# A change to a kernel

A Trainium2 kernel in Tile. Each change is traced through the code before it is run; then its result is given, and at the end why.

## The inputs

From the reference program:

~~~python
D_MODEL = 2048
BATCH = 1
SEQ = 256
DEPTH = 1
HG_HEADS = 8
HG_KDIM = 128
HG_VDIM = 128
HG_QF = HG_HEADS * HG_KDIM
HG_WIDTH = HG_HEADS * HG_VDIM
HG_CHUNK = 64
AT_HEADS = 16
AT_KV_HEADS = 2
AT_HEAD_DIM = 64
AT_GROUP = AT_HEADS // AT_KV_HEADS
AT_WIDTH = AT_HEADS * AT_HEAD_DIM
AT_KV_WIDTH = AT_KV_HEADS * AT_HEAD_DIM
WINDOW = 128
BLOCK = 128
D_FF = 4 * D_MODEL
EPS = 1e-6
SPLIT_SIZES = (HG_QF, HG_QF, HG_WIDTH, HG_WIDTH, AT_WIDTH, AT_KV_WIDTH, AT_KV_WIDTH, D_MODEL, D_MODEL)
D_IN = sum(SPLIT_SIZES)
kernel_name = "hybrid_hgrn2_swa_sink_gated"
_drawn_inputs = setup_inputs
def setup_inputs(seed: int = 0) -> dict:
    key = jax.random.key(seed)
    ks = jax.random.split(key, 14)
    f32 = jnp.float32
    L = DEPTH
    return {
        "x": jax.random.normal(ks[0], (BATCH, SEQ, D_MODEL), f32),
        "norm_mix": 1.0 + 0.1 * jax.random.normal(ks[1], (L, D_MODEL), f32),
        "w_in": jax.random.normal(ks[2], (L, D_MODEL, D_IN), f32) * D_MODEL ** -0.5,
        "lb_logits": 0.5 * jax.random.normal(ks[3], (L, HG_QF), f32),
        "hg_norm": 1.0 + 0.1 * jax.random.normal(ks[4], (L, HG_VDIM), f32),
        "q_norm": 1.0 + 0.1 * jax.random.normal(ks[5], (L, AT_HEAD_DIM), f32),
        "k_norm": 1.0 + 0.1 * jax.random.normal(ks[6], (L, AT_HEAD_DIM), f32),
        "sinks": 0.5 * jax.random.normal(ks[7], (L, AT_HEADS), f32),
        "w_hg_out": jax.random.normal(ks[8], (L, HG_WIDTH, D_MODEL), f32) * HG_WIDTH ** -0.5,
        "w_at_out": jax.random.normal(ks[9], (L, AT_WIDTH, D_MODEL), f32) * AT_WIDTH ** -0.5,
        "w_out": jax.random.normal(ks[10], (L, D_MODEL, D_MODEL), f32) * D_MODEL ** -0.5,
        "norm_ffn": 1.0 + 0.1 * jax.random.normal(ks[11], (L, D_MODEL), f32),
        "w_up": jax.random.normal(ks[12], (L, D_MODEL, D_FF), f32) * D_MODEL ** -0.5,
        "w_down": jax.random.normal(ks[13], (L, D_FF, D_MODEL), f32) * (0.5 * D_FF ** -0.5),
    }
def setup_inputs(seed=0):
    import zlib
    import numpy as np
    out = dict(_drawn_inputs(seed))
    spreads = {}
    factors = {'q_norm': 3.847, 'k_norm': 3.766, 'sinks': 36.931}
    for name, (base, spread) in spreads.items():
        noise = np.random.default_rng([zlib.crc32(name.encode()), seed]).standard_normal(out[name].shape)
        drawn = base * np.exp(spread * noise) if base else spread * noise
        out[name] = __import__('jax').numpy.asarray(drawn.astype(out[name].dtype))
    for name, factor in factors.items():
        out[name] = (out[name] * factor).astype(out[name].dtype)
    return out
~~~

## The kernel

This version passes the check below.

~~~python
import math
from contextlib import ExitStack
import numpy as np
import concourse.bass as bass
import concourse.tile as tile
from concourse import mybir
from concourse._compat import with_exitstack
F32 = mybir.dt.float32
F32R = mybir.dt.float32r
I32 = mybir.dt.int32
AF = mybir.ActivationFunctionType
ALU = mybir.AluOpType
AX = mybir.AxisListType
PSUM = bass.MemoryType.PSUM
P = 128
T = 256
D = 2048
KT = D // P
EPS = 1e-6
HG_HEADS = 8
AT_HEADS = 16
CHUNK = 64
D_FF = 8192
LN2 = math.log(2.0)
N_IN = 74
N_UP = D_FF // P
N_DOWN = 2 * KT * 2
C_ID, C_DIST, C_MASK = 0, 128, 512
R_ONES, R_BLK = 0, 128
C_W = 640
R_W = 256
P_NM, P_NF, P_LB, P_HGN, P_QN, P_KN, P_SINK = 0, 16, 32, 40, 41, 42, 43
P_W = 59
@with_exitstack
def trunk_kernel(
    ctx: ExitStack,
    tc: tile.TileContext,
    x: bass.AP,
    par: bass.AP,
    cst: bass.AP,
    csr: bass.AP,
    w_in: bass.AP,
    w_mix: bass.AP,
    w_out: bass.AP,
    w_up: bass.AP,
    w_down: bass.AP,
    out: bass.AP,
):
    nc = tc.nc
    ctx.enter_context(tc.manual_schedule())
    base = ctx.enter_context(tc.tile_pool(name="base", bufs=1))
    raws = ctx.enter_context(tc.tile_pool(name="raws", bufs=4))
    split = ctx.enter_context(tc.tile_pool(name="split", bufs=3))
    ev = ctx.enter_context(tc.tile_pool(name="ev", bufs=2))
    psm = ctx.enter_context(tc.tile_pool(name="psm", bufs=4, space=PSUM))
    pss = ctx.enter_context(tc.tile_pool(name="pss", bufs=4, space=PSUM))
    chunks = (
        [w_in[i] for i in range(N_IN)]
        + [w_mix[i] for i in range(KT)]
        + [w_out[i] for i in range(KT)]
        + [w_up[i] for i in range(N_UP // 2)]
        + [w_down[i] for i in range(N_DOWN // 2)]
        + [w_up[i] for i in range(N_UP // 2, N_UP)]
        + [w_down[i] for i in range(N_DOWN // 2, N_DOWN)]
    )
    S_MIX = N_IN
    S_OUT = S_MIX + KT
    S_FF = S_OUT + KT
    S_END = len(chunks)
    AHEAD = 3
    N_START = 4
    T_START = 10
    START_LEAD = 4
    params = base.tile([P, P_W], F32, name="params")
    consts = base.tile([P, C_W], F32, name="consts")
    cr = base.tile([P, R_W], F32R, name="cr")
    rstd = base.tile([P, T], F32, name="rstd")
    lb = base.tile([P, HG_HEADS], F32, name="lb")
    omlb = base.tile([P, HG_HEADS], F32, name="omlb")
    kn8 = base.tile([P, 1], F32, name="kn8")
    ident = consts[:, C_ID : C_ID + P]
    ones = cr[:, R_ONES : R_ONES + P]
    blk64 = cr[:, R_BLK : R_BLK + P]
    dist = consts[:, C_DIST : C_DIST + 384]
    mask = consts[:, C_MASK : C_MASK + P].bitcast(I32)
    hgn = params[:, P_HGN : P_HGN + 1]
    qng = params[:, P_QN : P_QN + 1]
    kng = params[:, P_KN : P_KN + 1]
    raw_of, hi_of, lo_of = {}, {}, {}
    def load(i):
        if i < S_END:
            raw_of[i] = raws.tile([P, KT, P], F32, tag="raw", name=f"raw{i}")
            nc.sync.dma_start(raw_of[i], chunks[i])
    def split_hi(h):
        i, q = divmod(h, 2)
        if N_START <= i < S_END:
            hi = hi_of[h] = split.tile([P, 8, P], F32R, tag="hi", bufs=4, name=f"hi{h}")
            nc.scalar.copy(hi, raw_of[i][:, 8 * q : 8 * q + 8, :])
    def split_lo(h):
        i, q = divmod(h, 2)
        if N_START <= i < S_END:
            lo = lo_of[h] = split.tile([P, 8, P], F32R, tag="lo", bufs=3, name=f"lo{h}")
            nc.vector.tensor_sub(lo, raw_of[i][:, 8 * q : 8 * q + 8, :], hi_of[h].bitcast(F32))
    def split_act(dst, src, copy=nc.scalar.copy):
        copy(dst[..., 0, :], src)
        nc.vector.tensor_sub(dst[..., 1, :], src, dst[..., 0, :].bitcast(F32))
    def mm_part(ps, act, k0, hi, lo, first, last):
        n = hi.shape[1]
        for k in range(n):
            nc.tensor.matmul(
                ps,
                lhsT=hi[:, k, :],
                rhs=act[:, k0 + k, :, :].rearrange("p a t -> p (a t)"),
                start=(first and k == 0),
                stop=False,
            )
            nc.tensor.matmul(
                ps[:, T : 2 * T],
                lhsT=lo[:, k, :],
                rhs=act[:, k0 + k, 0, :],
                start=False,
                stop=(last and k == n - 1),
            )
    def psum_main(i):
        return psm.tile([P, 2 * T], F32, tag="mm", name=f"mm{i}")
    def psum_side(n):
        return pss.tile([P, 512], F32, tag="sd", name=n)
    def total(ps, n):
        t = ev.tile([P, T], F32, tag="t", name=f"t{n}")
        s = ev.tile([P, T], F32, tag="s", bufs=3, name=f"s{n}")
        nc.scalar.copy(t, ps[:, T : 2 * T])
        nc.vector.tensor_add(s, ps[:, 0:T], t)
        return s
    def mean_eps(ps, n, v):
        nc.vector.tensor_scalar(v, ps, 1.0 / n, EPS, ALU.mult, ALU.add)
        return v
    def rsqrt_start(v, new, name):
        r, t = new(f"r_{name}"), new(f"t_{name}")
        nc.scalar.activation(r, v, AF.Ln)
        nc.scalar.activation(r, r, AF.Exp, scale=-0.5)
        nc.scalar.activation(t, r, AF.Square)
        return v, r, t
    def rsqrt_finish(v, r, t):
        nc.vector.scalar_tensor_tensor(t, t, -0.5, v, ALU.mult, ALU.mult)
        nc.vector.scalar_tensor_tensor(r, t, 1.5, r, ALU.add, ALU.mult)
        return r
    pools = {}
    def open_pool(name, bufs):
        st = ExitStack()
        pools[name] = (st, st.enter_context(tc.tile_pool(name=name, bufs=bufs)))
        return pools[name][1]
    def close_pool(name):
        pools.pop(name)[0].close()
    pe_side, post = {}, {}
    def at_pe(s, f):
        pe_side.setdefault(s, []).append(f)
    def at_post(s, f):
        post.setdefault(s, []).append(f)
    acts = {}
    def new_act(key, tag):
        acts[key] = base.tile([P, KT, 2, T], F32R, tag=tag, name=key)
        return acts[key]
    hT = new_act("hT", "A")
    xs = base.tile([P, KT, 2, T], F32, tag="C", name="xs")
    xv = xs[:, :, 0, :]
    sqv = xs[:, :, 1, :]
    nc.scalar.preload_act_table(AF.Exp)
    nc.scalar.dma_start(params, par)
    ap_pool = open_pool("aq", 1)
    aqz = ap_pool.tile([P, 8, T], F32, name="aqz")
    akz = ap_pool.tile([P, T], F32, name="akz")
    avz = ap_pool.tile([P, T], F32, name="avz")
    avt = ap_pool.tile([P, 2, P], F32, name="avt")
    start = open_pool("start", 6)
    cr0 = aqz[:, 0, :]
    raw0 = [start.tile([P, KT, P], F32, bufs=1, name=f"raw{i}") for i in range(N_START)]
    def load_x(lo, hi):
        nc.sync.dma_start(xv[:, lo:hi, :], x[:, lo:hi, :])
    def load_w(i, q):
        nc.sync.dma_start(raw0[i][:, 4 * q : 4 * q + 4, :], chunks[i][:, 4 * q : 4 * q + 4, :])
    load_x(0, 1)
    load_w(0, 0)
    load_x(1, 4)
    for i in range(1, N_START):
        load_w(i, 0)
    for q in range(1, 4):
        load_x(4 * q, 4 * q + 4)
        for i in range(N_START):
            load_w(i, q)
    load(N_START)
    load(N_START + 1)
    nc.sync.dma_start(cr0, csr)
    nc.sync.dma_start(consts, cst)
    load(N_START + 2)
    def x_part(lo, hi):
        for k in range(lo, hi):
            g = params[:, P_NM + k : P_NM + k + 1]
            nc.scalar.activation(hT[:, k, 0, :], xv[:, k, :], AF.Copy, scale=g)
            nc.vector.scalar_tensor_tensor(
                hT[:, k, 1, :], xv[:, k, :], g, hT[:, k, 0, :].bitcast(F32), ALU.mult, ALU.subtract
            )
        nc.gpsimd.tensor_mul(sqv[:, lo:hi, :], xv[:, lo:hi, :], xv[:, lo:hi, :])
    units = [(i, q) for q in range(4) for i in range(N_START)]
    start_w = {}
    def start_split(n):
        if n >= len(units):
            return
        i, q = units[n]
        if i == 0 and q > 0:
            x_part(4 * q, 4 * q + 4)
            nc.gpsimd.tensor_add(sqv[:, 0:4, :], sqv[:, 0:4, :], sqv[:, 4 * q : 4 * q + 4, :])
        src = raw0[i][:, 4 * q : 4 * q + 4, :]
        hi = start.tile([P, 4, P], F32R, tag="shi", name=f"shi{n}")
        lo = start.tile([P, 4, P], F32R, tag="slo", name=f"slo{n}")
        nc.scalar.copy(hi, src)
        nc.vector.tensor_sub(lo, src, hi.bitcast(F32))
        start_w[n] = hi, lo
    x_part(0, 1)
    start_split(0)
    x_part(1, 4)
    for n in range(1, START_LEAD):
        start_split(n)
    def fold_squares():
        for n in (2, 1):
            nc.gpsimd.tensor_add(sqv[:, 0:n, :], sqv[:, 0:n, :], sqv[:, n : 2 * n, :])
    def constants():
        nc.vector.tensor_copy(cr, cr0)
        nc.vector.tensor_scalar(kn8, kng, 0.125, None, ALU.mult)
    def lower_bounds():
        logit = params[:, P_LB : P_LB + HG_HEADS]
        nc.vector.tensor_sub(lb, logit, logit)
        nc.scalar.activation(lb, lb, AF.Exp)
        nc.scalar.preload_act_table(AF.Sqrt)
        nc.vector.reciprocal(omlb, lb)
        nc.vector.tensor_mul(lb, lb, omlb)
        nc.vector.tensor_sub(lb, lb, lb)
        nc.vector.tensor_scalar(omlb, lb, -1.0, 1.0, ALU.mult, ALU.add)
    def sums(ps, lhsT, hi, lo):
        nc.tensor.matmul(ps, lhsT=lhsT, rhs=hi, start=True, stop=False)
        nc.tensor.matmul(ps, lhsT=lhsT, rhs=lo, start=False, stop=True)
    def rstd_tile(src, name):
        box = {}
        def parts():
            box["p"] = ev.tile([P, 2, T], F32R, tag="q", bufs=1, name=f"q_{name}")
            split_act(box["p"], src())
        def pe():
            box["ps"] = psum_side(f"ms_{name}")
            sums(box["ps"][:, 0:T], ones, box["p"][:, 0, :], box["p"][:, 1, :])
        def fin():
            v = ev.tile([P, T], F32, tag="t", name=f"v_{name}")
            r = ev.tile([P, T], F32, tag="s", bufs=3, name=f"r_{name}")
            nc.vector.tensor_scalar(v, box["ps"][:, 0:T], 1.0 / D, EPS, ALU.mult, ALU.add)
            nc.scalar.activation(r, v, AF.Sqrt)
            nc.vector.reciprocal(rstd, r)
            nc.vector.tensor_mul(r, rstd, rstd)
            nc.vector.tensor_mul(r, r, v)
            nc.vector.tensor_scalar(r, r, -0.5, 1.5, ALU.mult, ALU.add)
            nc.vector.tensor_mul(rstd, rstd, r)
        return parts, pe, fin
    parts, pe, fin = rstd_tile(lambda: sqv[:, 0, :], "1")
    at_post(2, lower_bounds)
    at_post(8, constants)
    at_post(6, fold_squares)
    at_post(8, parts)
    at_pe(8, pe)
    at_post(9, fin)
    evac = {}
    def evac_z(ps, n, dst):
        s = total(ps, n)
        nc.gpsimd.tensor_mul(dst, s, rstd)
    hg = {}
    def to_hgrn():
        close_pool("start")
        hg["pool"] = hp = open_pool("hg", 1)
        hg["aT"] = [hp.tile([P, 4, P], F32, name=f"aT{i}") for i in range(2)]
        for t in hg["aT"]:
            nc.gpsimd.memset(t, 0.0)
    def group(g):
        b = 8 * g
        H = (2 * g, 2 * g + 1)
        st = {}
        def g2(n):
            return hg["pool"].tile([P, 2, T], F32, tag="g2", bufs=9, name=f"{n}_{g}")
        def g2r(n):
            return hg["pool"].tile([P, 4, P], F32R, tag="g2", bufs=9, name=f"{n}_{g}")
        def zt():
            if "z" not in st:
                st["z"] = hg["pool"].tile([P, 6, T], F32, tag="z", bufs=2, name=f"z_{g}")
            return st["z"]
        def vt():
            if "vT" not in st:
                st["vT"] = hg["pool"].tile([P, 2, T], F32, tag="vT", name=f"vT_{g}")
            return st["vT"]
        for j in range(6):
            evac[b + j] = [(1, 0, lambda ps, n, j=j: evac_z(ps, n, zt()[:, j, :]))]
        for j in range(2):
            evac[b + 6 + j] = [(1, 0, lambda ps, n, j=j: evac_z(ps, n, vt()[:, j, :]))]
        def post_sig():
            z = zt()
            sg = st["sg"] = hg["pool"].tile([P, 4, T], F32, tag="sg", name=f"sg_{g}")
            nc.scalar.activation(z[:, 0:2, :], z[:, 0:2, :], AF.Sigmoid)
            nc.scalar.activation(sg, z[:, 2:6, :], AF.Sigmoid)
        def post_fg():
            z = zt()
            for i, h in enumerate(H):
                nc.vector.tensor_scalar(
                    z[:, i, :], z[:, i, :], omlb[:, h : h + 1], lb[:, h : h + 1], ALU.mult, ALU.add
                )
            small = st["small"] = hg["pool"].tile([P, 2, T], I32, tag="g2", bufs=9, name=f"small_{g}")
            nc.vector.tensor_scalar(small, z[:, 0:2, :], 2.0**-60, None, ALU.is_lt)
        def post_ln():
            fg = zt()[:, 0:2, :]
            lf, lfb = g2("lf"), g2("lfb")
            nc.scalar.activation(lfb, fg, AF.Ln, scale=2.0**62)
            nc.scalar.activation(lf, fg, AF.Ln)
            nc.scalar.preload_act_table_set("natural_log_exp_and_others")
            st.update(lf=lf, lfb=lfb)
        def post_guard():
            z = zt()
            nc.gpsimd.tensor_scalar(st["lfb"], st["lfb"], -62.0 * LN2, None, ALU.add)
            kf = st["kf"] = g2("kf")
            nc.gpsimd.tensor_scalar(kf, z[:, 0:2, :], -1.0, 1.0, ALU.mult, ALU.add)
            nc.gpsimd.tensor_mul(z[:, 2:6, :], z[:, 2:6, :], st["sg"])
        def scan_view():
            return st["lf"].rearrange("p i (c a r) -> p (i c) a r", c=4, a=8)
        def post_pick():
            nc.vector.copy_predicated(st["lf"], st["small"], st["lfb"])
        def post_runs():
            v = scan_view()
            for r in range(1, 8):
                nc.vector.tensor_add(v[:, :, :, r], v[:, :, :, r], v[:, :, :, r - 1])
        def post_scan():
            v = scan_view()
            for a in range(1, 8):
                nc.vector.tensor_add(v[:, :, a, 7], v[:, :, a, 7], v[:, :, a - 1, 7])
            nc.vector.tensor_add(
                v[:, :, 1:8, 0:7], v[:, :, 1:8, 0:7], v[:, :, 0:7, 7:8].broadcast_to([P, 8, 7, 7])
            )
        def chunked(t):
            return t.rearrange("p i (c r) -> p (i c) r", c=4)
        def post_diff():
            c = chunked(st["lf"])
            d1, d2 = st["d1"], st["d2"] = g2("d1"), g2("d2")
            nc.vector.tensor_sub(chunked(d1), c, c[:, :, 31:32].broadcast_to([P, 8, CHUNK]))
            nc.gpsimd.tensor_sub(chunked(d2), c[:, :, 63:64].broadcast_to([P, 8, CHUNK]), c)
        def post_exp1():
            en = st["en"] = g2("en")
            nc.scalar.activation(en, st["d1"], AF.Exp, scale=-1.0)
            nc.scalar.activation(st["d1"], st["d1"], AF.Exp)
        def post_exp2():
            nc.scalar.activation(st["lf"], st["lf"], AF.Exp)
            nc.scalar.activation(st["d2"], st["d2"], AF.Exp)
        def pe9():
            ps = psum_side(f"vtr_{g}")
            for t in range(2):
                for i in range(2):
                    nc.tensor.transpose(
                        ps[:, (2 * t + i) * P : (2 * t + i + 1) * P], st["vT"][:, i, t * P : (t + 1) * P], ident
                    )
            st["ps9"] = ps
        def post9():
            z, kf = zt(), st["kf"]
            q4 = z[:, 2:4, :].rearrange("p i (c r) -> p i c r", c=4)
            k4, grow, rest = (t.rearrange("p i (c r) -> p i c r", c=4) for t in (kf, st["lf"], st["d2"]))
            qq, kk, cross, carry, vtok = (g2(n) for n in ("qq", "kk", "cross", "carry", "vtok"))
            x4 = cross.rearrange("p a (i t c) -> p a i t c", i=2, t=2)
            y4 = carry.rearrange("p a (i t c) -> p a i t c", i=2, t=2)
            nc.vector.tensor_mul(qq, z[:, 2:4, :], st["d1"])
            nc.vector.tensor_mul(kk, kf, st["en"])
            nc.gpsimd.tensor_mul(x4[:, 1], k4[:, :, 0::2, :], rest[:, :, 0::2, :])
            nc.gpsimd.tensor_mul(y4[:, 0, :, 1, :], k4[:, :, 1, :], rest[:, :, 1, :])
            nc.vector.tensor_mul(x4[:, 0], q4[:, :, 1::2, :], grow[:, :, 1::2, :])
            nc.gpsimd.tensor_mul(y4[:, 1, :, 0, :], q4[:, :, 2, :], grow[:, :, 2, :])
            wide = [P, 2, CHUNK]
            nc.gpsimd.tensor_mul(y4[:, 0, :, 0, :], x4[:, 1, :, 0, :], grow[:, :, 1, 63:64].broadcast_to(wide))
            nc.gpsimd.tensor_mul(y4[:, 1, :, 1, :], x4[:, 0, :, 1, :], grow[:, :, 2, 63:64].broadcast_to(wide))
            nc.scalar.copy(vtok.rearrange("p i t -> p (i t)"), st["ps9"])
            st.update(
                qq=qq,
                kk=kk,
                x4=x4,
                y4=carry.rearrange("p a (i c) -> p a i c", i=2),
                vtok=vtok.rearrange("p i (t c) -> p (i t) c", t=2),
            )
        def pe10():
            psk = psum_side(f"kst_{g}")
            psa = psum_side(f"a_{g}")
            x4, y4 = st["x4"], st["y4"]
            for t in range(2):
                for i in range(2):
                    o = (2 * t + i) * P
                    for r in range(2):
                        tok = slice(t * P + r * CHUNK, t * P + (r + 1) * CHUNK)
                        nc.tensor.matmul(
                            psa[r * CHUNK : (r + 1) * CHUNK, o + r * CHUNK : o + (r + 1) * CHUNK],
                            lhsT=st["kk"][:, i, tok],
                            rhs=st["qq"][:, i, tok],
                            start=True,
                            stop=True,
                        )
                    nc.tensor.matmul(
                        psa[0:CHUNK, o + CHUNK : o + P], lhsT=x4[:, 1, i, t, :], rhs=x4[:, 0, i, t, :], start=True, stop=True
                    )
            for i in range(2):
                nc.tensor.transpose(psk[:, i * P : (i + 1) * P], y4[:, 0, i, :], ident)
            st.update(psk=psk, psa=psa)
        def post10():
            aT = hg["aT"][g % 2]
            kst = st["kst"] = hg["pool"].tile([P, 2, P], F32, tag="kst", name=f"kst_{g}")
            nc.scalar.copy(kst, st["psk"][:, 0:T].rearrange("p (n c) -> p n c", n=2))
            psa = st["psa"].rearrange("p (n c) -> p n c", n=4)
            for r in range(2):
                rows, cols = slice(r * CHUNK, (r + 1) * CHUNK), slice(r * CHUNK, P)
                nc.vector.copy_predicated(
                    aT[rows, :, cols],
                    mask[rows, cols].unsqueeze(1).broadcast_to([CHUNK, 4, P - r * CHUNK]),
                    psa[rows, :, cols],
                )
            st["aT"] = aT
        def pe11():
            ps = st["psS"] = psum_side(f"kv_{g}")
            for i in range(2):
                nc.tensor.matmul(
                    ps[:, i * P : (i + 1) * P], lhsT=st["kst"][:, i, :], rhs=st["vtok"][:, i, :], start=True, stop=True
                )
        def post11():
            S = st["S"] = hg["pool"].tile([P, 2, P], F32, tag="S", name=f"S_{g}")
            nc.scalar.copy(S, st["psS"][:, 0:T].rearrange("p (n c) -> p n c", n=2))
        def pe12():
            ps = psum_side(f"o_{g}")
            for i in range(2):
                for t in range(2):
                    o = i * T + t * P
                    nc.tensor.matmul(
                        ps[:, o : o + P],
                        lhsT=st["vtok"][:, 2 * t + i, :],
                        rhs=st["aT"][:, 2 * t + i, :],
                        start=True,
                        stop=t == 0,
                    )
                nc.tensor.matmul(ps[:, o : o + P], lhsT=st["S"][:, i, :], rhs=st["y4"][:, 1, i, :], start=False, stop=True)
            st["pso"] = ps
        def post12():
            o = st["o"] = hg["pool"].tile([P, 2, T], F32, tag="o", name=f"o_{g}")
            sq = st["sq"] = g2("osq")
            hi = st["sqh"] = g2r("osqh")
            ps = st["pso"].rearrange("p (i t) -> p i t", i=2)
            nc.scalar.activation(hi.rearrange("p n c -> p (n c)"), st["pso"], AF.Square)
            nc.vector.tensor_copy(o, ps)
            nc.gpsimd.tensor_mul(sq, o, o)
            nc.gpsimd.tensor_mul(o, o, zt()[:, 4:6, :])
        def post12b():
            lo = st["sql"] = g2r("osql")
            flat = "p i t -> p (i t)"
            nc.vector.tensor_sub(
                lo.rearrange("p n c -> p (n c)"),
                st["sq"].rearrange(flat),
                st["sqh"].rearrange("p n c -> p (n c)").bitcast(F32),
            )
        def pe13():
            ps = psum_side(f"oms_{g}")
            sums(ps, ones, *(st[n].rearrange("p n c -> p (n c)") for n in ("sqh", "sql")))
            st["psn"] = ps
        def post13():
            st["v"] = mean_eps(st["psn"].rearrange("p (i t) -> p i t", i=2), P, g2("ov"))
        def post13b():
            st["r"] = rsqrt_start(st["v"], g2, f"o{g}")
        def post14():
            o = st["o"]
            r = rsqrt_finish(*st["r"])
            nc.vector.scalar_tensor_tensor(o, o, hgn, r, ALU.mult, ALU.mult)
        def post15():
            split_act(acts["oact"][:, 2 * g : 2 * g + 2], st["o"])
        for kind, off, f in (
            (at_post, 13, post_sig),
            (at_post, 14, post_fg),
            (at_post, 15, post_ln),
            (at_post, 16, post_guard),
            (at_post, 17, post_pick),
            (at_post, 18, post_runs),
            (at_post, 19, post_scan),
            (at_post, 20, post_diff),
            (at_pe, 20, pe9),
            (at_post, 21, post_exp1),
            (at_post, 22, post_exp2),
            (at_post, 23, post9),
            (at_pe, 25, pe10),
            (at_post, 26, post10),
            (at_pe, 27, pe11),
            (at_post, 28, post11),
            (at_pe, 29, pe12),
            (at_post, 30, post12),
            (at_post, 31, post12b),
            (at_pe, 32, pe13),
            (at_post, 33, post13),
            (at_post, 34, post13b),
            (at_post, 36, post14),
            (at_post, 37, post15),
        ):
            kind(16 * g + off + (g == 0), f)
    for g in range(4):
        group(g)
    gp = {}
    def to_gates():
        close_pool("hg")
        gp["gates"] = open_pool("gates", 1)
        gp["g"] = gp["gates"].tile([P, 32, T], F32, name="gates_t")
        gp["at"] = open_pool("at", 2)
        gp["kd"] = gp["at"].tile([P, 2, 2, T], F32R, bufs=1, name="kd")
    S_AK, S_AV, S_AQ, S_G = 32, 33, 34, 42
    T_GATES = 91
    evac[S_AK] = [(1, 0, lambda ps, n: evac_z(ps, n, akz))]
    evac[S_AV] = [(1, 0, lambda ps, n: evac_z(ps, n, avz))]
    for j in range(8):
        evac[S_AQ + j] = [(1, 0, lambda ps, n, j=j: evac_z(ps, n, aqz[:, j, :]))]
    def avpe():
        gp["avps"] = psum_side("avps")
        for t in range(2):
            nc.tensor.transpose(gp["avps"][:, t * P : (t + 1) * P], avz[:, t * P : (t + 1) * P], ident)
    def avpost():
        nc.scalar.copy(avt, gp["avps"][:, 0:T].rearrange("p (t d) -> p t d", t=2))
    at_pe(2 * S_AV + 4, avpe)
    at_post(2 * S_AV + 5, avpost)
    def qknorm(s, z, gain, n, name):
        st = {}
        def new(m, dt=F32):
            return hg["pool"].tile([P, 512], dt, tag="g2", bufs=9, name=m)[:, 0:n]
        def a():
            sq, hi = st["sq"], st["hi"] = new(f"nq_{name}"), new(f"nh_{name}", F32R)
            nc.scalar.activation(hi, z, AF.Square)
            nc.gpsimd.tensor_mul(sq, z, z)
        def a2():
            st["lo"] = new(f"nl_{name}", F32R)
            nc.vector.tensor_sub(st["lo"], st["sq"], st["hi"].bitcast(F32))
        def b():
            st["ps"] = psum_side(f"nps_{name}")
            sums(st["ps"][:, 0:n], blk64, st["hi"], st["lo"])
        def c():
            st["v"] = mean_eps(st["ps"][:, 0:n], 64, new(f"nv_{name}"))
        def c2():
            st["r"] = rsqrt_start(st["v"], new, f"n{name}")
        def d():
            r = rsqrt_finish(*st["r"])
            nc.vector.scalar_tensor_tensor(z, z, gain, r, ALU.mult, ALU.mult)
        at_post(s, a)
        at_post(s + 1, a2)
        at_pe(s + 2, b)
        at_post(s + 3, c)
        at_post(s + 4, c2)
        at_post(s + 5, d)
    halves = (slice(0, 64), slice(64, P))
    def stack_k():
        kd = gp["kd"]
        for n, own in enumerate(halves):
            for r in halves:
                nc.scalar.copy(kd[r, n, 0, :], akz[own, :])
        for n, own in enumerate(halves):
            for r in halves:
                nc.vector.tensor_sub(kd[r, n, 1, :], akz[own, :], kd[own, n, 0, :].bitcast(F32))
    qs = {}
    def stack_q(j):
        t = qs[j] = gp["at"].tile([P, 2, T], F32R, tag="qs", bufs=3, name=f"qs_{j}")
        for n, own in enumerate(halves):
            nc.scalar.copy(t[own, n, :], aqz[own, j, :])
        for n, own in enumerate(halves):
            nc.vector.tensor_sub(t[halves[1 - n], n, :], aqz[own, j, :], t[own, n, :].bitcast(F32))
    qknorm(68, akz, kn8, T, "k")
    at_post(T_GATES, stack_k)
    for j, t in enumerate((74, 78, 82, 85)):
        qknorm(t, aqz[:, 2 * j : 2 * j + 2, :].rearrange("p j t -> p (j t)"), qng, 512, f"q{j}")
    def pair(j, s):
        st = {}
        heads = (j, j + 8)
        def pool():
            return gp["at"]
        def a():
            st["ps"] = []
            for n in range(2):
                ps = psum_side(f"s_{j}_{n}")
                kd = gp["kd"]
                for m in range(2):
                    nc.tensor.matmul(
                        ps[:, P : P + T], lhsT=qs[j][:, n, P:T], rhs=kd[:, n, m, :], start=m == 0, stop=m == 1
                    )
                for m in range(2):
                    nc.tensor.matmul(
                        ps[:, 0:P], lhsT=qs[j][:, n, 0:P], rhs=kd[:, n, m, 0:P], start=m == 0, stop=m == 1
                    )
                st["ps"].append(ps)
        def a2():
            sc = pool().tile([P, 2, 384], F32, tag="sc", name=f"sc_{j}")
            mx = pool().tile([P, 2, 2], F32, tag="mx", name=f"mx_{j}")
            for n, h in enumerate(heads):
                nc.vector.scalar_tensor_tensor(
                    sc[:, n, :],
                    dist,
                    float(np.float32(2.0 ** (-8.0 * (h + 1.0) / AT_HEADS))),
                    st["ps"][n][:, 0:384],
                    ALU.mult,
                    ALU.add,
                )
            nc.vector.tensor_reduce(mx[:, :, 0:1], sc[:, :, 0:P], AX.X, ALU.max)
            nc.vector.tensor_reduce(mx[:, :, 1:2], sc[:, :, P:384], AX.X, ALU.max)
            for n, h in enumerate(heads):
                nc.vector.tensor_scalar(
                    mx[:, n, :], mx[:, n, :], params[:, P_SINK + h : P_SINK + h + 1], -1.0, ALU.max, ALU.mult
                )
            st.update(sc=sc, mx=mx)
        def b():
            sc, mx = st["sc"], st["mx"]
            sm = pool().tile([P, 2, 2], F32, tag="sm", name=f"sm_{j}")
            es = pool().tile([P, 2, 2], F32, tag="es", name=f"es_{j}")
            for n, h in enumerate(heads):
                for q, sl in enumerate((slice(0, P), slice(P, 384))):
                    nc.scalar.activation(
                        sc[:, n, sl], sc[:, n, sl], AF.Exp, bias=mx[:, n, q : q + 1], accum_out=sm[:, n, q : q + 1]
                    )
                nc.scalar.activation(es[:, n, :], mx[:, n, :], AF.Exp, bias=params[:, P_SINK + h : P_SINK + h + 1])
            st.update(sm=sm, es=es)
        def b2():
            sc, sm = st["sc"], st["sm"]
            nc.vector.tensor_add(sm, sm, st["es"])
            nc.vector.reciprocal(sm, sm)
            for n in range(2):
                nc.gpsimd.tensor_scalar(sc[:, n, 0:P], sc[:, n, 0:P], sm[:, n, 0:1], None, ALU.mult)
                nc.scalar.activation(sc[:, n, P:384], sc[:, n, P:384], AF.Copy, scale=sm[:, n, 1:2])
        def c():
            st["pt"] = []
            for n in range(2):
                ps = psum_side(f"pt_{j}_{n}")
                for m in range(3):
                    nc.tensor.transpose(
                        ps[:, m * P : (m + 1) * P], st["sc"][:, n, m * P : (m + 1) * P], ident
                    )
                st["pt"].append(ps)
        def c2():
            pT = pool().tile([P, 2, 384], F32, tag="pT", bufs=1, name=f"pT_{j}")
            nc.scalar.copy(pT[:, 0, :], st["pt"][0][:, 0:384])
            nc.vector.tensor_copy(pT[:, 1, :], st["pt"][1][:, 0:384])
            st["pT"] = pT
        def d():
            ps = psum_side(f"po_{j}")
            for n in range(2):
                r = slice(64 * n, 64 * n + 64)
                nc.tensor.matmul(ps[r, 0:T], lhsT=avt[:, 0, r], rhs=st["pT"][:, n, 0:T], start=True, stop=False)
            for n in range(2):
                r = slice(64 * n, 64 * n + 64)
                nc.tensor.matmul(ps[r, P:T], lhsT=avt[:, 1, r], rhs=st["pT"][:, n, T:384], start=False, stop=True)
            st["po"] = ps
        def d2():
            split_act(acts["oact"][:, 8 + j], st["po"][:, 0:T])
        at_post(s - 1, lambda: stack_q(j))
        at_pe(s, a)
        at_post(s + 1, a2)
        at_post(s + 2, b)
        at_post(s + 3, b2)
        at_pe(s + 5, c)
        at_post(s + 6, c2)
        at_pe(s + 8, d)
        at_post(s + 9, d2)
    for j in range(8):
        pair(j, 93 + 6 * j)
    S_SIG = 73
    def evac_gate(ps, n):
        i = n - S_G
        dst = gp["g"][:, i, :]
        evac_z(ps, n, dst)
        if n >= S_SIG:
            nc.scalar.activation(dst, dst, AF.Sigmoid)
    for i in range(32):
        evac[S_G + i] = [(1, 0, evac_gate)]
    def sig_batch(lo, hi):
        v = gp["g"][:, lo:hi, :]
        nc.scalar.activation(v, v, AF.Sigmoid)
    nb = S_SIG - S_G
    at_post(2 * S_SIG, lambda: close_pool("at"))
    for q in range(4):
        lo, hi = nb * q // 4, nb * (q + 1) // 4
        at_post(2 * S_SIG + q, lambda lo=lo, hi=hi: sig_batch(lo, hi))
    def evac_mix(j):
        y = {}
        def branch(b):
            def f(ps, n):
                y[b] = total(ps, f"{n}_{b}")
                nc.gpsimd.tensor_mul(y[b], y[b], gp["g"][:, 16 * b + j, :])
                if b:
                    nc.gpsimd.tensor_add(y[0], y[0], y[1])
            return f
        return [(0, 0, branch(0)), (1, 0, branch(1)), (1, 1, lambda ps, n: split_act(acts["mixT"][:, j], y[0]))]
    for j in range(KT):
        evac[S_MIX + j] = evac_mix(j)
    def open_ff():
        close_pool("gates")
        close_pool("aq")
        p = open_pool("ff", 1)
        gp["x2"] = p.tile([P, KT, T], F32, name="x2")
        acts["h2"] = p.tile([P, KT, 2, T], F32R, name="h2")
        gp["acc"] = p.tile([P, T], F32, name="acc")
        gp["sq"] = p.tile([P, T], F32, name="sqt")
        for q in range(4):
            nc.sync.dma_start(gp["x2"][:, 4 * q : 4 * q + 4, :], x[:, 4 * q : 4 * q + 4, :])
    def add_out(ps, j):
        xj = gp["x2"][:, j, :]
        nc.vector.tensor_add(xj, xj, ps[:, T : 2 * T])
        nc.vector.tensor_add(xj, xj, ps[:, 0:T])
    def next_act(j):
        xj = gp["x2"][:, j, :]
        g = params[:, P_NF + j : P_NF + j + 1]
        h2 = acts["h2"]
        nc.scalar.activation(h2[:, j, 0, :], xj, AF.Copy, scale=g)
        nc.vector.scalar_tensor_tensor(
            h2[:, j, 1, :], xj, g, h2[:, j, 0, :].bitcast(F32), ALU.mult, ALU.subtract
        )
        if j == 0:
            nc.gpsimd.tensor_mul(gp["acc"], xj, xj)
        else:
            nc.gpsimd.tensor_mul(gp["sq"], xj, xj)
            nc.gpsimd.tensor_add(gp["acc"], gp["acc"], gp["sq"])
    for j in range(KT):
        evac[S_OUT + j] = [
            (1, 0, lambda ps, n, j=j: add_out(ps, j)),
            (1, 1, lambda ps, n, j=j: next_act(j)),
        ]
    parts, pe, fin = rstd_tile(lambda: gp["acc"], "2")
    at_post(2 * S_FF + 1, parts)
    at_pe(2 * S_FF + 1, pe)
    at_post(2 * S_FF + 2, fin)
    def evac_up(k):
        box = {}
        def f(ps, n):
            box["s"] = s = total(ps, n)
            nc.vector.scalar_tensor_tensor(s, s, 0.0, rstd, ALU.max, ALU.mult)
        def q(ps, n):
            nc.scalar.activation(box["s"], box["s"], AF.Square)
            split_act(acts[f"u{k // 16}"][:, k % 16], box["s"], nc.gpsimd.tensor_copy)
        return [(1, 0, f), (1, 1, q)]
    def evac_down(j, half):
        def f(ps, n):
            add_out(ps, j)
            if half == 1:
                nc.sync.dma_start(out[:, j, :], gp["x2"][:, j, :])
        return [(1, 0, f)]
    jobs = []
    for i in range(N_IN):
        jobs.append(("one", lambda: hT, evac[i]))
    for i in range(KT):
        jobs.append(("mix", lambda: acts["oact"], evac[S_MIX + i]))
    for i in range(KT):
        jobs.append(("one", lambda: acts["mixT"], evac[S_OUT + i]))
    for half in range(2):
        for k in range(32):
            jobs.append(("one", lambda: acts["h2"], evac_up(k)))
        for j in range(KT):
            jobs.append(("d0", lambda: acts["u0"], None))
            jobs.append(("d1", lambda: acts["u1"], evac_down(j, half)))
    assert len(jobs) == S_END
    fresh = {8: [("oact", "C")], S_MIX + 1: [("mixT", "A")], S_FF + 1: [("u0", "A"), ("u1", "C")]}
    due = {}
    def finish(ef, half, tick, ps, i):
        for which, delay, f in ef or ():
            if which == half:
                due.setdefault(tick + delay, []).append(lambda f=f: f(ps, i))
    ps = None
    start_ps = []
    for tick in range(2 * S_END + 2):
        i, odd = divmod(tick, 2)
        if not odd:
            if i >= N_START:
                load(i + AHEAD)
            for key, tag in fresh.get(i, ()):
                new_act(key, tag)
        if tick == 2 * N_START:
            to_hgrn()
        if tick == T_GATES:
            to_gates()
        if tick == 2 * S_OUT + 1:
            open_ff()
        split_hi(tick + 3)
        split_lo(tick + 2)
        for f in due.pop(tick, ()):
            f()
        if i < N_START:
            for n in (2 * tick, 2 * tick + 1):
                j, q = units[n]
                if q == 0:
                    start_ps.append(psum_main(j) if j < 2 else psum_side(f"mm{j}"))
                mm_part(start_ps[j], hT, 4 * q, *start_w.pop(n), q == 0, q == 3)
                start_split(n + START_LEAD)
                if q == 3:
                    finish(jobs[j][2], 1, T_START + j // 2, start_ps[j], j)
        elif i < S_END:
            kind, act, ef = jobs[i]
            if kind == "mix" or (kind != "d1" and not odd):
                ps = psum_main(tick)
            first = kind == "mix" or (kind != "d1" and not odd)
            last = kind == "mix" or (kind != "d0" and odd == 1)
            mm_part(ps, act(), 8 * odd, hi_of.pop(tick), lo_of.pop(tick), first, last)
            t0 = tick + 1 + 2 * (i == S_FF)
            if i < N_START + 4:
                t0 = max(t0, T_START + i // 2)
            if i >= S_G:
                t0 = max(t0, T_GATES + i - S_G)
            finish(ef, odd, t0, ps, i)
        for f in post.get(tick, []):
            f()
        for f in pe_side.get(tick, []):
            f()
    close_pool("ff")
_PROGRAM_INPUTS = ("xT", "par", "cst", "csr", "w_in_t", "w_mix_t", "w_out_t", "w_up_t", "w_down_t")
def _constants():
    c = np.zeros((P, C_W), np.float32)
    r = np.zeros((P, R_W), np.float32)
    i = np.arange(P)
    s, q = i[:, None], i[None, :]
    same = (s // CHUNK) == (q // CHUNK)
    neg = np.float32(-3.0e38)
    own = np.where(s >= q, -(s - q), neg)
    prev = np.where(q > s, -(s + P - q), neg)
    c[:, C_ID : C_ID + P] = np.eye(P, dtype=np.float32)
    c[:, C_DIST : C_DIST + P] = own
    c[:, C_DIST + P : C_DIST + 2 * P] = prev
    c[:, C_DIST + 2 * P : C_DIST + 3 * P] = own
    c[:, C_MASK : C_MASK + P] = s <= q
    r[:, R_ONES : R_ONES + P] = 1.0
    r[:, R_BLK : R_BLK + P] = same
    return c, r
def _tiles(w):
    k, f = w.shape
    return np.ascontiguousarray(w.reshape(k // P, P, f // P, P).transpose(2, 1, 0, 3))
def _layout(inputs):
    g = {n: np.asarray(v) for n, v in inputs.items()}
    x = g["x"].reshape(T, D)
    xT = np.ascontiguousarray(x.reshape(T, KT, P).transpose(2, 1, 0))
    par = np.empty((P, P_W), np.float32)
    par[:, P_NM : P_NM + KT] = g["norm_mix"].reshape(KT, P).T
    par[:, P_NF : P_NF + KT] = g["norm_ffn"].reshape(KT, P).T
    par[:, P_LB : P_LB + HG_HEADS] = g["lb_logits"].reshape(HG_HEADS, P).T
    par[:, P_HGN] = g["hg_norm"].reshape(P)
    par[:, P_QN] = np.tile(g["q_norm"].reshape(64), 2)
    par[:, P_KN] = np.tile(g["k_norm"].reshape(64), 2)
    par[:, P_SINK : P_SINK + AT_HEADS] = g["sinks"].reshape(1, AT_HEADS)
    perm = np.concatenate(
        [np.concatenate([np.arange(64 * j, 64 * j + 64), np.arange(64 * (j + 8), 64 * (j + 8) + 64)]) for j in range(8)]
    )
    o_q, o_f, o_i, o_g, o_aq, o_ak, o_av, o_hg = 0, 1024, 2048, 3072, 4096, 5120, 5248, 5376
    order = []
    for gr in range(4):
        for o in (o_f, o_q, o_g, o_i):
            order.append(np.arange(o + 256 * gr, o + 256 * gr + 256))
    order.append(np.arange(o_ak, o_ak + 128))
    order.append(np.arange(o_av, o_av + 128))
    order.append(o_aq + perm)
    order.append(np.arange(o_hg, o_hg + 4096))
    order = np.concatenate(order)
    w_in_t = _tiles(g["w_in"].reshape(D, -1)[:, order])
    w_mix = np.concatenate([g["w_hg_out"].reshape(1024, D), g["w_at_out"].reshape(1024, D)[perm]], axis=0)
    w_down = g["w_down"].reshape(2, 2, KT, P, KT, P)
    w_down_t = np.ascontiguousarray(w_down.transpose(0, 4, 1, 3, 2, 5)).reshape(N_DOWN, P, KT, P)
    cst, csr = _constants()
    return {
        "xT": xT,
        "par": par,
        "cst": cst,
        "csr": csr,
        "w_in_t": w_in_t,
        "w_mix_t": _tiles(w_mix),
        "w_out_t": _tiles(g["w_out"].reshape(D, D)),
        "w_up_t": _tiles(g["w_up"].reshape(D, D_FF)),
        "w_down_t": w_down_t,
    }
def kernel(**inputs):
    import concourse.bacc as _bacc
    from concourse.bass_utils import run_bass_kernel_spmd as _run
    arrays = _layout(inputs)
    nc = _bacc.Bacc("TRN2", target_bir_lowering=False, num_devices=1)
    args = [
        nc.dram_tensor(n, arrays[n].shape, mybir.dt.from_np(arrays[n].dtype), kind="ExternalInput").ap()
        for n in _PROGRAM_INPUTS
    ]
    out = nc.dram_tensor("outT", (P, KT, T), F32, kind="ExternalOutput").ap()
    with tile.TileContext(nc) as tc:
        trunk_kernel(tc, *args, out)
    r = _run(nc, [arrays], core_ids=[0])
    o = r.results[0]["outT"]
    return np.ascontiguousarray(o.transpose(2, 1, 0)).reshape(1, T, D)
~~~

## The check

Each version is built for the chip and then run in the instruction-level simulator with its race detector on. The run must end, and the outputs must be finite and agree with the reference within bounds. A version can fail by a data race, a semaphore race, a deadlock, NaN or inf, wrong values, a read of memory that it has not written, or a refusal by the build. The simulator fills memory that was never written with NaN and refuses most reads of bytes that still belong to an earlier tile. Tile gives a tile its slot at its first write; tiles of one tag take their slots in the order in which the code first writes them, while other ready work may be reordered; a deadlock over slots is found when the kernel is built. The race detector takes semaphore waits and drains, with what follows from them, as order. Queue order serves between TensorE's matmuls and transposes, except in the row-tile case below; on another engine it does not order a compute instruction's write after an earlier compute instruction's read, whatever the distance. It also counts as data races, when nothing orders them, two engines on one PSUM bank and 32-partition quadrant, reads included; two matmuls from different row tiles of one tiling mode into one bank and quadrant; and two Pool instructions in which different Q7 cores both read or both write the same 16 partitions, the cores being counted from each operand's start partition. A wait on an engine's compute instruction covers its earlier compute instructions. Most reads of SBUF or PSUM bytes last written under another tensor's name are refused, padding included.

## Change 1, to the kernel above

~~~diff
--- before.py
+++ after.py
@@ -36,6 +36,7 @@
     ctx: ExitStack,
     tc: tile.TileContext,
     x: bass.AP,
+    x_tok: bass.AP,
     par: bass.AP,
     cst: bass.AP,
     csr: bass.AP,
@@ -163,7 +164,7 @@
     hT = new_act("hT", "A")
     xs = base.tile([P, KT, 2, T], F32, tag="C", name="xs")
     xv = xs[:, :, 0, :]
-    sqv = xs[:, :, 1, :]
+    xtok = xs[:, :, 1, :]
     nc.scalar.preload_act_table(AF.Exp)
     nc.scalar.dma_start(params, par)
     ap_pool = open_pool("aq", 1)
@@ -188,9 +189,11 @@
         for i in range(N_START):
             load_w(i, q)
     load(N_START)
-    load(N_START + 1)
     nc.sync.dma_start(cr0, csr)
     nc.sync.dma_start(consts, cst)
+    for t in range(2):
+        nc.sync.dma_start(xtok[:, 8 * t : 8 * t + 8, :], x_tok[t].rearrange("p (m c) -> p m c", m=8))
+    load(N_START + 1)
     load(N_START + 2)
     def x_part(lo, hi):
         for k in range(lo, hi):
@@ -199,7 +202,6 @@
             nc.vector.scalar_tensor_tensor(
                 hT[:, k, 1, :], xv[:, k, :], g, hT[:, k, 0, :].bitcast(F32), ALU.mult, ALU.subtract
             )
-        nc.gpsimd.tensor_mul(sqv[:, lo:hi, :], xv[:, lo:hi, :], xv[:, lo:hi, :])
     units = [(i, q) for q in range(4) for i in range(N_START)]
     start_w = {}
     def start_split(n):
@@ -208,7 +210,6 @@
         i, q = units[n]
         if i == 0 and q > 0:
             x_part(4 * q, 4 * q + 4)
-            nc.gpsimd.tensor_add(sqv[:, 0:4, :], sqv[:, 0:4, :], sqv[:, 4 * q : 4 * q + 4, :])
         src = raw0[i][:, 4 * q : 4 * q + 4, :]
         hi = start.tile([P, 4, P], F32R, tag="shi", name=f"shi{n}")
         lo = start.tile([P, 4, P], F32R, tag="slo", name=f"slo{n}")
@@ -220,9 +221,6 @@
     x_part(1, 4)
     for n in range(1, START_LEAD):
         start_split(n)
-    def fold_squares():
-        for n in (2, 1):
-            nc.gpsimd.tensor_add(sqv[:, 0:n, :], sqv[:, 0:n, :], sqv[:, n : 2 * n, :])
     def constants():
         nc.vector.tensor_copy(cr, cr0)
         nc.vector.tensor_scalar(kn8, kng, 0.125, None, ALU.mult)
@@ -257,13 +255,38 @@
             nc.vector.tensor_scalar(r, r, -0.5, 1.5, ALU.mult, ALU.add)
             nc.vector.tensor_mul(rstd, rstd, r)
         return parts, pe, fin
-    parts, pe, fin = rstd_tile(lambda: sqv[:, 0, :], "1")
+    sm = base.tile([P, 4, 2], F32, name="sm1")
+    dg = base.tile([P, 2, 2, P], F32R, name="dg1")
+    rps = []
+    def squares(t):
+        part = xtok[:, 8 * t : 8 * t + 8, :]
+        nc.scalar.activation(part, part, AF.Square, accum_out=sm[:, 3, t : t + 1])
+    def norm_tok():
+        v, r, q, w = (sm[:, i, :] for i in range(4))
+        nc.vector.tensor_scalar(v, w, 1.0 / D, EPS, ALU.mult, ALU.add)
+        nc.scalar.activation(q, v, AF.Sqrt)
+        nc.vector.reciprocal(r, q)
+        nc.vector.tensor_mul(q, r, r)
+        nc.vector.tensor_mul(q, q, v)
+        nc.vector.tensor_scalar(q, q, -0.5, 1.5, ALU.mult, ALU.add)
+        nc.vector.tensor_mul(r, r, q)
+        for t in range(2):
+            nc.scalar.activation(dg[:, 0, t, :], ident, AF.Copy, scale=r[:, t : t + 1])
+            nc.vector.scalar_tensor_tensor(
+                dg[:, 1, t, :], ident, r[:, t : t + 1], dg[:, 0, t, :].bitcast(F32), ALU.mult, ALU.subtract
+            )
+    def norm_pe():
+        rps.append(psum_side("rstd1"))
+        sums(rps[0][:, 0:T], ones, *(dg[:, a].rearrange("p t c -> p (t c)") for a in range(2)))
+    def norm_post():
+        nc.scalar.copy(rstd, rps[0][:, 0:T])
     at_post(2, lower_bounds)
-    at_post(8, constants)
-    at_post(6, fold_squares)
-    at_post(8, parts)
-    at_pe(8, pe)
-    at_post(9, fin)
+    at_post(4, lambda: squares(0))
+    at_post(5, lambda: squares(1))
+    at_post(6, constants)
+    at_post(7, norm_tok)
+    at_pe(8, norm_pe)
+    at_post(9, norm_post)
     evac = {}
     def evac_z(ps, n, dst):
         s = total(ps, n)
@@ -806,7 +829,7 @@
         for f in pe_side.get(tick, []):
             f()
     close_pool("ff")
-_PROGRAM_INPUTS = ("xT", "par", "cst", "csr", "w_in_t", "w_mix_t", "w_out_t", "w_up_t", "w_down_t")
+_PROGRAM_INPUTS = ("xT", "x_tok", "par", "cst", "csr", "w_in_t", "w_mix_t", "w_out_t", "w_up_t", "w_down_t")
 def _constants():
     c = np.zeros((P, C_W), np.float32)
     r = np.zeros((P, R_W), np.float32)
@@ -859,6 +882,7 @@
     cst, csr = _constants()
     return {
         "xT": xT,
+        "x_tok": np.ascontiguousarray(x.reshape(2, P, D)),
         "par": par,
         "cst": cst,
         "csr": csr,
~~~

### Trace

1. The diff, hunk by hunk.
- New DRAM argument `x_tok` after `x`.
- `sqv` becomes `xtok = xs[:, :, 1, :]`, in tile `xs` (tag "C").
- Load order: `load(4)`, `cr0`, `consts`, two DMAs into `xtok`, `load(5)`, `load(6)`, all on `nc.sync`.
- `x_part` loses its GpSimd square.
- `start_split` loses its GpSimd add.
- `fold_squares` is removed.
- New base tiles `sm1` [128,4,2] F32 and `dg1` [128,2,2,128] F32R; new `squares`, `norm_tok`, `norm_pe` (one "sd" PSUM tile), `norm_post`; ticks 4 to 9 rescheduled, `constants` moved from 8 to 6.
- `_PROGRAM_INPUTS` and `_layout` gain `x_tok`, shape (2,128,2048).

2. Argument order. The signature runs x, x_tok, par, cst, csr; the tuple runs "xT", "x_tok", "par", "cst", "csr". They match.

3. The new DMAs. `xtok` is [128,16,256]. For t=0 the destination is k=0..7, for t=1 k=8..15, each [128,8,256]. The source `x_tok[t]` is [128,2048], rearranged with m=8, so c=256. Partition p of part t holds token 128t+p, all 2048 features. Both sides are F32, so there is no cast, with 1 KiB runs. In each k row of `xs` the elements 0..255 belong to `xv` and 256..511 to `xtok`; no byte is named twice. Even if the two views were tracked as overlapping, that adds waits only from later-traced to earlier-traced instructions, which closes no cycle.

4. Slots of "raw" (bufs=4). Loads 4, 5, 6 still take three slots in that order; the first in-loop load is `load(7)` at tick 8. Moving `load(5)` behind four DMAs changes no slot.

5. Removed GpSimd block. It ordered the squares after the x loads and fed `parts`. `sqv` has no reader left. The `xv` readers in `x_part` keep their own dependence on `load_x`. Tag "C" passes to `oact` at tick 16 (`fresh` key 8); the last accessors of `xs` are now `x_part(12,16)` and `squares(1)` at tick 5, both traced earlier. The "q", "t" and "s" tiles of the first `rstd_tile` disappear, which only frees slots.

6. `squares`. `nc.scalar.activation(part, part, AF.Square, accum_out=sm[:, 3, t : t + 1])` reads and writes the same 3-D pattern, 2048 elements a partition, on SBUF. The passing code's `accum_out` has a single free dimension, so does the sum span both dimensions here? The Trainium skill, "ScalarE activation tables: per-element evaluation and per-set limits", states that the results are added along the free dim into the engine's accumulator, and the output is one value per partition. That gives sm[p,3,t] = the sum of squares of token 128t+p. An element is read before its own write, and no element depends on another.

7. Table state. `lower_bounds` at tick 2 preloads Sqrt; Square runs at ticks 4 and 5, Sqrt at tick 7. The neighbours on ScalarE are copies from `split_hi`, `start_split` and `x_part`. The Trainium skill, "ScalarE: Activation LUTs", says a compiler pass places a load before every activation that needs one, so a missing function is covered. The same page warns that sqrt is loose; step 8 shows the refinement is kept.

8. `norm_tok`. `v, r, q, w` are rows 0, 1, 2, 3 of `sm`. Row 3 column 0 is written at tick 4, column 1 at tick 5, read at tick 7. v is written from w; q = sqrt(v); r = 1/q; q = r·r·v; q = 1.5 − 0.5q; r = r·q. This is the Newton step of `fin`, and every row is written before it is read. All operands start at partition 0. The back-to-back VectorE read-after-write pairs are tracked accesses of one tile outside any critical section, so Tile emits their waits. Does `sm` collide with the attention's `sm`? `pair.b` and `b2` assign their own local `sm`, from pool "at"; the closures `squares` and `norm_tok` see the outer one, which is never rebound.

9. The diagonal. `dg[:, 0, t, :]` = ident·r[p,t], rounded to F32R; `dg[:, 1, t, :]` = ident·r − hi. With t=0,1 all four [128,128] blocks are written: 2·2·128·4 = 2048 bytes a partition. `ident` comes from `consts`, whose DMA is traced before the loop. The scale is an F32 [128,1] SBUF pointer, and both producers write an F32R destination, as a matmul operand of that type needs.

10. `norm_pe`. `dg[:, a]` is [128,2,128], contiguous, flattened to [128,256]. `sums` computes out[m, 128t+c] = Σ_p 1·dg[p,a,t,c] = r[c,t], hi with `start=True`, then lo added. Column 128t+c is token 128t+c on every partition m, the layout `evac_z` multiplies by. `ones` lies in `cr`, written by `constants` at tick 6, before tick 8. N=256 fits one bank, and no other group shares the tile.

11. Moved `constants`. It reads `cr0 = aqz[:, 0, :]` (DMA before the loop) and `kng`. `aqz[:,0]` is next written by the evacuation of job 34, far later. The move opens nothing.

12. "sd" slots (bufs=4). `mm2` and `mm3` are taken at tick 1 and released at tick 11 (T_START + 1). `rstd1` is the third, at tick 8, as "ms_1" was, and is released at tick 9. The next is `vtr_0` at tick 21. Only ScalarE reads the bank, after the second matmul.

13. First read of `rstd`. `norm_post` writes it at tick 9. Jobs 0 and 1 evacuate at tick 10; job 4 (odd tick 9) has t0 = max(10, 12) = 12. The write comes first. The second norm rewrites `rstd` as before.

14. Space. Base grows by 2048 + 32 bytes for the whole kernel, so is the peak near the limit? In KiB a partition: base has A 32, C 32, consts 2.5, cr 1, rstd 1, small tiles about 0.4, total 68.9. raws 32, split 7×4 = 28, ev 2+3+2 = 7. The fixed part is 135.9.
- Start: aq 11, start 32 + 6×2 + 6×2 = 56; total 202.9, new 204.9.
- HGRN: aT 4, g2 18, z 12, vT 2, sg 4, kst 1, S 1, o 2 = 44, plus 11; about 193.
- Attention: gates 32, at (kd 4, qs 6, sc 6, pT 3, small) 19.2, plus 11; new about 200.2.
- FFN: 16+32+2 = 50; about 188.
The Trainium skill, "SBUF — State Buffer", gives about 208 KiB usable. The start phase in bytes: A, C 65536; consts 2560; cr 1024; rstd 1024; params 256; lb 32, omlb 32, kn8 32; sm1 32; dg1 2048; base 72576. raws 32768, split 28672, ev 7168, aq 11264, start 57344. Sum 209792, leaving about 3000 bytes. Padding each of the five small tiles to 128 bytes costs under 400 more. It fits; the builder's exact reserve is not printed.

15. Weighing. No race, unwritten read or slot cycle turned up, and the token mapping holds from `x_tok` to `rstd`. The riskiest new access is the in-place Square with `accum_out` on the strided `xtok` view, whose result is read only by `nc.vector.tensor_scalar(v, w, 1.0 / D, EPS, ...)` at tick 7, after both columns are written. The second risk is the SBUF margin of about 3000 bytes in the start phase, which would show as a refusal. The version is expected to pass.

Verdict before the run: it passes the check (chance of passing: 80 in 100).

### Result

The version passed the check. It also gave the right result on a Trainium2 chip.

## Why change 1 passed

A near version read memory that it had not written, or went out of bounds:

~~~text
RuntimeError: Attempt to read data for sbuf tensor rstd_78 (id: 9) accessed memory that's uninitialized
~~~

From that version to this one:

~~~diff
--- before.py
+++ after.py
@@ -282,10 +282,10 @@
         nc.scalar.copy(rstd, rps[0][:, 0:T])
     at_post(2, lower_bounds)
-    at_post(5, lambda: squares(0))
-    at_post(6, lambda: squares(1))
-    at_post(7, constants)
-    at_post(8, norm_tok)
-    at_pe(9, norm_pe)
-    at_post(10, norm_post)
+    at_post(4, lambda: squares(0))
+    at_post(5, lambda: squares(1))
+    at_post(6, constants)
+    at_post(7, norm_tok)
+    at_pe(8, norm_pe)
+    at_post(9, norm_post)
     evac = {}
     def evac_z(ps, n, dst):
~~~

The riskiest place is the tick on which `rstd` is first written. The rule comes from the code's main loop: within a tick, `for f in due.pop(tick, ())` is traced before `for f in post.get(tick, [])`, and a read gets a wait only on a write traced before it.

Jobs 0 and 1 finish with `finish(jobs[j][2], 1, T_START + j // 2, start_ps[j], j)`, so their evacuation is due at tick 10 + 0 = 10. There `evac_z` runs `nc.gpsimd.tensor_mul(dst, s, rstd)`. The line `at_post(9, norm_post)` traces `nc.scalar.copy(rstd, rps[0][:, 0:T])` one tick earlier, which is the last tick that works. The kernel before the change was protected the same way by `at_post(9, fin)`.

The near version has `at_post(10, norm_post)`. At tick 10 the due list comes first, so the GpSimd multiply for job 0, and then the one for job 1, is traced before any write of `rstd`. That fits the message, an uninitialized read of `rstd_78`. The message names the tensor but not the instruction; these two multiplies are the only reads of `rstd` traced before the write, since jobs 2 and 3 are due at tick 11. On a chip the first forget-gate projections would be scaled by stale bytes (not run). The passing version was also run on a chip and gave the right result.

The trace in hindsight. Step 13 decided it: write at tick 9, first read at tick 10. It did not state that the margin is zero because `due` precedes `post`, and step 15 ranked other risks above it.

Step 5 is loosely worded in "the last accessors of `xs` are now `x_part(12,16)` and `squares(1)` at tick 5": `x_part(12,16)` is traced by `start_split(12)` at tick 4 (n = 8, lead 4); only `squares(1)` is at tick 5. Step 5 is false in "Tag "C" passes to `oact` at tick 16": tick 16 is only the `tile()` call, and the slot is given at the first write, `post15` of group 0 at tick 37 + 1 = 38. Both accessors precede either tick, so the conclusion stands.

Step 14's sum of 209792 bytes recounts, but it rested on an unprinted reserve; the build accepted it. Step 6's doubt about `accum_out` over two free dimensions is settled by the simulator and the chip run.

To carry over. When the producer of a tile is moved in a tick-scheduled kernel, find the tick of its first reader and check the order of the lists inside one tick. Here a write in `post` must come at least one tick before a read in `due`.
